# A change to a kernel

A Trainium2 kernel in raw Bass. Each change is traced through the code before it is run; then its result is given, and at the end why.

## The inputs

From the reference program:

~~~python
D_MODEL = 2048
BATCH = 1
SEQ = 256
DEPTH = 1
D_INNER_A = 3 * D_MODEL // 2
HEAD_DIM_A = 64
N_HEADS_A = D_INNER_A // HEAD_DIM_A
N_GROUPS_A = 8
HEADS_PER_GROUP = N_HEADS_A // N_GROUPS_A
D_STATE_A = 128
CONV_A = 4
CHUNK = 256
CONV_DIM_A = D_INNER_A + 2 * N_GROUPS_A * D_STATE_A
D_S5 = D_MODEL // 2
S5_GROUP = 16
N_GROUPS_S5 = D_S5 // S5_GROUP
S5_STATE = 64
D_FF = 256 * ((8 * D_MODEL // 3 + 255) // 256)
CONV_FFN = 3
EPS = 1e-6
DT_MIN = 1e-3
DT_MAX = 1e-1
EIG_MAX = -1e-4
IN_COLS = D_INNER_A + CONV_DIM_A + N_HEADS_A + D_S5 + 2 * D_MODEL
kernel_name = "hybrid_ssd_s5_gated_convffn"
~~~

The reference program's inputs, by name, type and shape:

~~~text
x: float32 [1, 256, 2048]
norm_mix_w: float32 [1, 2048]
w_in: float32 [1, 2048, 13360]
conv_a_w: float32 [1, 4, 5120]
conv_a_b: float32 [1, 5120]
dt_bias: float32 [1, 48]
a_log: float32 [1, 48]
d_a: float32 [1, 48]
norm_a_w: float32 [1, 3072]
w_proj_a: float32 [1, 3072, 2048]
s5_lam_re: float32 [1, 64, 64]
s5_lam_im: float32 [1, 64, 64]
s5_log_dt: float32 [1, 64]
s5_b_re: float32 [1, 64, 64, 16]
s5_b_im: float32 [1, 64, 64, 16]
s5_c_re: float32 [1, 64, 16, 64]
s5_c_im: float32 [1, 64, 16, 64]
s5_d: float32 [1, 1024]
w_s5_glu: float32 [1, 1024, 4096]
w_out: float32 [1, 2048, 2048]
norm_ffn_w: float32 [1, 2048]
w_up: float32 [1, 2048, 11264]
conv_ffn_w: float32 [1, 3, 11264]
conv_ffn_b: float32 [1, 11264]
w_down: float32 [1, 5632, 2048]
norm_final_w: float32 [2048]
~~~

## The kernel

This version passes the check below. Parts that the changes do not touch are left out, as marked.

~~~python
import math
from contextlib import ExitStack
import numpy as np
import concourse.bass as bass
from concourse import mybir
F32, F32R, I32 = mybir.dt.float32, mybir.dt.float32r, mybir.dt.int32
ALU, ACTF = mybir.AluOpType, mybir.ActivationFunctionType
ds = bass.ds
P = 128
L = 256
D_MODEL, D_INNER, D_S5, D_FF = 2048, 3072, 1024, 5632
HEADS, GROUPS = 48, 8
HPG = HEADS // GROUPS
HALF = HPG // 2
TPG = D_INNER // GROUPS // P
EPS, EIG_MAX = 1e-6, -1e-4
KT = D_MODEL // P
S5T = 32
RING = 4
UNIT = 4 * 256
ML = L + P
PHASES = {"u0": (1, 4, 1), "dt": (1, 4, 1), "u": (3, 4, 3), "zx": (24, 4, 4), "bc": (8, 4, 4), "gate": (16, 4, 2),
          "proj": (8, 6, 2), "glu": (16, 2, 2), "out": (8, 4, 2), "up": (44, 4, 2), "down": (8, 11, 4)}
UNIT0, GROUP0, N_UNITS, N_ALL = {}, {}, 0, 0
for _n, (_g, _q, _b) in PHASES.items():
    UNIT0[_n], GROUP0[_n] = N_UNITS, N_ALL
    N_UNITS, N_ALL = N_UNITS + _g * _q, N_ALL + _g
PARM = {}
# ... lines 29 to 33 left out
N_PARM = _at
LOG2E, LN2_HI, LN2_LO = 1.4426950408889634, 0.693359375, -2.12194440054690583e-4
MAGIC = 12582912.0
TWO_PI = 6.2831850
class Tally:
    def __init__(self, eng, sem):
        self.eng, self.sem, self.n, self.i, self.per, self.start = eng, sem, 0, None, 0, 0
    def enter(self, i, per, first=0):
        self.i, self.per, self.first, self.start = i, per, first, self.n
    def leave(self, turns):
        assert self.n - self.start == self.per, f"{self.n - self.start} steps in a turn, not {self.per}"
        self.i, self.n = None, self.start + (turns - self.first) * self.per
    def begun(self, ins):
        ins.then_inc(self.sem, 1)
        self.n += 1
    def hold(self, but=0):
        n = self.n - but
        self.eng.wait_ge(self.sem, n if self.i is None else self.i * self.per + (n - self.first * self.per))
    def done(self, ins):
        self.begun(ins)
        self.hold()
def build_program(nc, a, out):
    ctx = ExitStack()
    with ctx:
        base = nc.sbuf_base + -nc.sbuf_base % 64
        room = nc.sbuf_usable_end - base
        K = 1024
        def at(name, shape, dt, off):
            size = 4 * math.prod(shape[1:])
            assert off + size <= room, (name, off, size, room)
            return nc.alloc_sbuf_tensor_at(name, shape, dt, offset=base + off)
# ... lines 65 to 68 left out
        zx = at("zx", [P, 24, 2, L], F32, 80 * K)
# ... lines 70 to 75 left out
        xin = at("xin", [P, KT, L], F32, 152 * K)
        ub = at("ub", [P, 8, L], F32, 168 * K)
        h = at("h", [P, KT, L], F32, 168 * K)
        yb_hl = at("yb_hl", [P, 8, 2 * L], F32R, 181 * K)
        tab = [at("tab0", [P, 2, L], F32, 128 * K), at("tab1", [P, 2, L], F32, 150 * K)]
        ang = at("ang", [P, 2, L], F32, 130 * K)
        rot1 = at("rot1", [P, 2, L], F32, 132 * K)
        rot2 = at("rot2", [P, 2, L], F32, 134 * K)
        st = [[at(f"st{r}{k}", [P, 2, L], F32, int(off * K)) for k, off in enumerate(pair)]
              for r, pair in enumerate(((136, 199), (180.5, 182.5), (184.5, 186.5), (188.5, 190.5)))]
        bz = at("bz", [P, 2, P], F32, 138 * K)
        sx = at("sx", [P, 2, L], F32, 139 * K)
        ubs = at("ubs", [P, L], F32, 141 * K)
        cz = at("cz", [P, 4, 2, 32], F32, 142 * K)
        cfold = at("cfold", [P, 2, S5T, 16], F32, 143 * K)
        iota = at("iota", [P, L], F32, 147 * K)
        angm = at("angm", [P, 2, L], F32, 148 * K)
        s5in = at("s5in", [P, 3, S5T], F32, 125 * K)
        craw = at("craw", [P, 2, S5T, 16], F32, 112 * K)
        ctmp = at("ctmp", [P, 2, S5T, 16], F32, 116 * K)
        s5p = at("s5p", [P, 21, S5T], F32, 120 * K)
        s5i = at("s5i", [P, S5T], I32, 123 * K)
        iotai = at("iotai", [P, L], I32, 124 * K)
        xsq = at("xsq", [P, 4, 4, L], F32, 48 * K)
        W = 176 * K
        dec = [at(f"dec{k}", [P, HALF, ML], F32, W + k * 4608) for k in range(2)]
        xst = at("xst", [P, TPG, L], F32, W + 9216)
        xtok = at("xtok", [P, 2, HPG * 64], F32, W + 12288)
        cbm = at("cbm", [P, ML], F32, W + 15360)
        mask = at("mask", [P, ML], F32, W + 16896)
        mask_in = at("mask_in", [P, ML], F32, W + 18432)
        ident = at("ident", [P, P], F32, W + 19968)
        dtt = at("dtt", [P, 2, HEADS], F32, W + 20480)
        dtw = at("dtw", [P, 7, L], F32, W)
        ncz = at("ncz", [P, 4, 32], F32, W + 20864)
        ubx = at("ubx", [P, L], F32, W)
        C = W + 21 * K
        hw = at("hw", [P, 2, L], F32, 189 * K)
        hsum = at("hsum", [P, 2, L], F32, C)
        tsum = at("tsum", [P, 2, L], F32, C + 2048)
        bst = at("bst", [P, L], F32, C + 2048)
        cpad = at("cpad", [P, 2, L + 4], F32, C + 4096)
        parm = at("parm", [P, N_PARM], F32, C + 6208)
        rs = at("rs", [P, L], F32, C + 8832)
        sq = at("sq", [P, 2, L], F32, 185 * K)
        sqacc = at("sqacc", [P, 2, L], F32, 187 * K)
        ones = at("ones", [P, P], F32, C + 9856)
        s5k = at("s5k", [P, 2, S5T], F32, C + 10368)
        dtp = at("dtp", [P, 3], F32, C + 10624)
        scr = nc.dram_tensor("decay_rows", (HEADS, L), F32).ap()
        psum = ctx.enter_context(nc.psum_tensor("psum", [P, 8, 512], F32))
        BU = [psum[:, 6:8, 0:L], psum[:, 4:6, L:2 * L]]
        YS5 = psum[:, 5, 0:L]
        CB, XP = psum[:, 4, 0:ML], [psum[:, 5, 0:ML], psum[:, 6, 0:ML]]
        YY = [psum[:, 7, 0:L], psum[:, 7, L:2 * L], psum[:, 4, 0:L]]
        NS = psum[:, 7, 0:L]
        DTT = psum[:, 5, 0:2 * HEADS].rearrange("p (s h) -> p s h", s=2)
        def sem(name):
            return ctx.enter_context(nc.semaphore(name))
        x_in, w_in, b_in = [[sem(f"{n}{k}") for k in range(4)] for n in ("x_in", "w_in", "b_in")]
        parm_in, s5_in, h_in, out_done, scr_w = map(sem, ("parm_in", "s5_in", "h_in", "out_done", "scr_w"))
        dec_in = [sem("dec_in0"), sem("dec_in1")]
        hi_ready, lo_ready, unit_used, hsum_ready, sum_ready = map(
            sem, ("hi_ready", "lo_ready", "unit_used", "hsum_ready", "sum_ready"))
        dve_step, act_step, pool_step, const_ready = map(sem, ("dve_step", "act_step", "pool_step", "const_ready"))
        c_in = sem("c_in")
        xsq_sum, xwhi_ready, xwlo_ready, hw_ready, hwhi_ready, hwlo_ready = map(
            sem, ("xsq_sum", "xwhi_ready", "xwlo_ready", "hw_ready", "hwhi_ready", "hwlo_ready"))
        xsq_ready, sq_ready, sqacc_ready, ns_ready, rs_ready, v_ready, vhi_ready, vlo_ready = map(
            sem, ("xsq_ready", "sq_ready", "sqacc_ready", "ns_ready", "rs_ready", "v_ready", "vhi_ready", "vlo_ready"))
        dtp_in, dt_in, dt_exp, dt_row, dt_T, dt_v = map(sem, ("dtp_in", "dt_in", "dt_exp", "dt_row", "dt_T", "dt_v"))
        s5_square, s5_inv, s5p_ready, u_ready, iota_ready, angm_ready = map(
            sem, ("s5_square", "s5_inv", "s5p_ready", "u_ready", "iota_ready", "angm_ready"))
        ubs_ready, ncz_ready, bu_used, modulus_ready, ubx_in = map(
            sem, ("ubs_ready", "ncz_ready", "bu_used", "modulus_ready", "ubx_in"))
        th_ready, sincos, bu_ready, ang_ready, tab_ready, x5_ready, y5_ready, cz_ready, y5_out, y5_gelu, y5_hi, y5_lo = map(
            sem, ("th_ready", "sincos", "bu_ready", "ang_ready", "tab_ready", "x5_ready", "y5_ready", "cz_ready",
                  "y5_out", "y5_gelu", "y5_hi", "y5_lo"))
        tap_ready = sem("tap_ready")
        z_done, conv_done, xbc_done, staged, cb_ready, xp_ready, scan_ready, exp_ready, m_ready, y_ready = map(
            sem, ("z_done", "conv_done", "xbc_done", "staged", "cb_ready", "xp_ready", "scan_ready", "exp_ready",
                  "m_ready", "y_ready"))
        ns_free = sem("ns_free")
        ysum_ready, yz_ready, ysq_ready, yns_ready, yrs_ready, yv_ready, yhi_ready, ylo_ready = map(
            sem, ("ysum_ready", "yz_ready", "ysq_ready", "yns_ready", "yrs_ready", "yv_ready", "yhi_ready", "ylo_ready"))
        ga_sig, gb_sig, glu_sig, m_sum, m_hi, m_lo, conv2_done, silu2_done, f_sum, f_hi, f_lo = map(
            sem, ("ga_sig", "gb_sig", "glu_sig", "m_sum", "m_hi", "m_lo", "conv2_done", "silu2_done", "f_sum",
                  "f_hi", "f_lo"))
        block = ctx.enter_context(nc.Block())
        def col(name, n):
            return parm[:, ds(n + PARM[name], 1)]
        def sums(g, half):
            b = 2 * (g % 2)
            return psum[:, b:b + 2, half * L:half * L + L]
        @block.sync
        def _(sp):
            for c in range(4):
                sp.dma_start(xin[:, 4 * c:4 * c + 4, :], a["x"][:, 4 * c:4 * c + 4, :]).then_inc(x_in[c], 16)
                if c == 0:
                    sp.dma_start(parm[:, :], a["parm"]).then_inc(parm_in, 16)
                sp.dma_start(raw[:, c, :], a["w_u"][c]).then_inc(w_in[c], 16)
                if c == 0:
                    sp.dma_start(s5in[:, :, :], a["s5_lam"]).then_inc(s5_in, 16)
            sp.dma_start(dtp[0:HEADS, 0:2], a["dtp"]).then_inc(dtp_in, 16)
            sp.dma_start(craw[:, :, :, :], a["s5_c"]).then_inc(c_in, 16)
            for name in list(PHASES)[1:]:
                groups, quads, per = PHASES[name]
                with sp.Fori(0, groups // per) as i:
                    for j in range(per * quads):
                        n = UNIT0[name] + j
                        sp.wait_ge(lo_ready, i * (per * quads) + (n - RING + 1))
                        first = 4 if name == "u" else 0
                        sp.dma_start(raw[:, n % RING, :],
                                     a["w_" + name][ds(i * (per * quads) + (first + j), 1), :, :]
                                     .rearrange("o p n -> (o p) n")).then_inc(w_in[n % RING], 16)
            for c in range(4):
                sp.wait_ge(v_ready, 4 + c + 1)
                sp.dma_start(out[:, 4 * c:4 * c + 4, :], vn[:, 4 * c:4 * c + 4, :]).then_inc(out_done, 16)
            sp.wait_ge(out_done, 64)
        @block.gpsimd
        def _(pool):
            step = Tally(pool, pool_step)
            G = nc.gpsimd
            nc.gpsimd.memset(ones[:, :], 1.0).then_inc(const_ready, 1)
            step.done(nc.gpsimd.memset(bz[:, :, :], 0.0))
            def load_b(blk, r):
                for k, at_r in ((0, r), (1, r ^ 2)):
                    for g in range(2):
                        row = 32 * at_r + 16 * g
                        pool.dma_start(bz[row:row + 16, k, 64 * g:64 * g + 64],
                                       a["s5_b"][ds(blk * 8 + (2 * r + g), 1), :, k, :]
                                       .rearrange("o c n -> (o c) n")).then_inc(b_in[r], 16)
            def swap_u(blk):
                for to, frm in ((0, 64), (64, 0)):
                    pool.dma_start(ubx[to:to + 64, :], ub[frm:frm + 64, ds(blk, 1), :]
                                   .rearrange("p o n -> p (o n)")).then_inc(ubx_in, 16)
            def load_decay(g, half):
                rows = scr[ds(g * HPG + half * HALF, HALF), :]
                for lo, off in ((0, 0), (P, L)):
                    pool.dma_start(dec[half][:, :, off:off + L - lo],
                                   rows[:, lo:L].rearrange("(o h) n -> o h n", o=1).to_broadcast([P, HALF, L - lo])
                                   ).then_inc(dec_in[half], 16)
            for r in range(4):
# ... lines 219 to 232 left out
            def both(to, x, c, y, op0, op1):
                step.done(G.tensor_scalar(s5p[:, 20, :], x, c, None, op0))
                step.done(G.tensor_tensor(to, s5p[:, 20, :], y, op1))
            def horner(to, x, coefs):
                step.done(G.tensor_scalar(to, x, coefs[0], None, ALU.mult))
                for c in coefs[1:]:
                    both(to, to, c, x, ALU.add, ALU.mult)
            def mul(to, x, y, op=ALU.mult):
                step.done(G.tensor_tensor(to, x, y, op))
# ... lines 242 to 244 left out
            pool.wait_ge(const_ready, 10)
            G.tensor_copy(iota[:, :], iotai[:, :]).then_inc(iota_ready, 1)
            step.done(G.tensor_scalar(s[0], s5in[:, 0, :], EIG_MAX, None, ALU.min))
            mul(s[14], s[0], s[0])
# ... lines 249 to 267 left out
            for _ in range(8):
                both(s[8], s[8], 2.0, s[8], ALU.add, ALU.mult)
            G.tensor_scalar(modulus, s[8], 1.0, None, ALU.add).then_inc(modulus_ready, 1)
            pool.wait_ge(modulus_ready, 1)
            pool.wait_ge(sincos, 2)
            both(s[11], s[10], 2.0, s[10], ALU.mult, ALU.mult)
            mul(s[12], modulus, s[11])
            mul(s[12], s[8], s[12], ALU.subtract)
            mul(s[13], modulus, s[9])
            pool.wait_ge(dt_row, 1)
            pool.dma_start(scr[:, :], dtw[0:HEADS, 5, :]).then_inc(scr_w, 16)
            pool.wait_ge(s5_inv, 1)
            mul(s[16], s[12], s[0])
            mul(s[17], s[13], lam_im)
            mul(s[16], s[16], s[17], ALU.add)
            mul(s[16], s[16], s[15])
            mul(s[18], s[13], s[0])
            mul(s[19], s[12], lam_im)
            mul(s[18], s[18], s[19], ALU.subtract)
            mul(s[18], s[18], s[15])
            def wide(k):
                return s5p[:, k:k + 1, :].rearrange("p o j -> p j o").to_broadcast([P, S5T, 16])
            cr, ci, t0, t1 = craw[:, 0], craw[:, 1], ctmp[:, 0], ctmp[:, 1]
            pool.wait_ge(c_in, 16)
            mul(t0, cr, wide(16))
            mul(t1, ci, wide(18))
            mul(cfold[:, 0], t0, t1, ALU.subtract)
            mul(t0, cr, wide(18))
            mul(t1, ci, wide(16))
            step.done(G.tensor_scalar(t0, t0, -1.0, None, ALU.mult))
            G.tensor_tensor(cfold[:, 1], t0, t1, ALU.subtract).then_inc(s5p_ready, 1)
            def fill_c(blk):
                for g in range(2):
                    rows, at_g = slice(64 * g, 64 * g + 64), slice(16 * g, 16 * g + 16)
                    G.tensor_copy(cz[rows, :, :, at_g], cfold[rows, :, ds(blk * 4, 4), :]
                                  .rearrange("p c r n -> p r c n")).then_inc(cz_ready, 1)
                    pool.wait_ge(cz_ready, blk * 2 + (g + 1))
            pool.wait_ge(u_ready, 1)
            swap_u(0)
            pool.wait_ge(s5p_ready, 1)
            fill_c(0)
            pool.wait_ge(u_ready, 4)
            with pool.Fori(0, 7) as i:
                pool.wait_ge(bu_ready, i * 2 + 1)
                load_b(i + 1, 0)
                load_b(i + 1, 1)
                pool.wait_ge(bu_ready, i * 2 + 2)
                G.tensor_copy(ubs[:, :], ub[:, ds(i + 1, 1), :].rearrange("p o n -> p (o n)")).then_inc(ubs_ready, 1)
                swap_u(i + 1)
                load_b(i + 1, 2)
                load_b(i + 1, 3)
                pool.wait_ge(y5_ready, i + 1)
                fill_c(i + 1)
            pool.wait_ge(scr_w, 16)
            pool.wait_ge(dt_v, 1)
            pool.wait_ge(bu_ready, 16)
            load_decay(0, 0)
            pool.wait_ge(y5_ready, 8)
            load_decay(0, 1)
            with pool.Fori(0, GROUPS - 1) as i:
                for half in range(2):
                    pool.wait_ge(y_ready, i * 2 + (half + 1))
                    load_decay(i + 1, half)
            pool.wait_ge(unit_used, UNIT0["out"])
            pool.dma_start(h[:, :, :], a["x"]).then_inc(h_in, 16)
            for n in range(2):
                pool.wait_ge(ns_ready, n + 1)
                pool.wait_ge(sum_ready, GROUP0["out" if n == 0 else "down"])
                nc.gpsimd.memset(sqacc[:, :, :], 0.0).then_inc(sqacc_ready, 1)
                with pool.Fori(0, 8 - n) as i:
                    pool.wait_ge(sqacc_ready, i + (9 * n + 1))
                    pool.wait_ge(sq_ready, i + (8 * n + 1))
                    nc.gpsimd.tensor_tensor(sqacc[:, :, :], sqacc[:, :, :], sq[:, :, :],
                                            ALU.add).then_inc(sqacc_ready, 1)
        @block.scalar
        def _(act):
            step = Tally(act, act_step)
            fn = nc.scalar.activation
            def split_hi(n, ahead=0):
                s = n % RING
                act.wait_ge(w_in[s], ahead * (16 // RING) + 16 * (n // RING + 1))
                if n >= RING:
                    act.wait_ge(unit_used, ahead + (n - RING + 1))
                fn(whi[:, s, :], raw[:, s, :], ACTF.Copy).then_inc(hi_ready, 1)
            def take_hsum(g, end, gi=0, ui=0):
                act.wait_ge(unit_used, ui + end)
                if g:
                    act.wait_ge(sum_ready, gi + g)
                tiles = slice(0, 1 if g == GROUP0["dt"] else 2)
                fn(hsum[:, tiles, :], sums(g, 1)[:, tiles, :], ACTF.Copy).then_inc(hsum_ready, 1)
            def root(count, to, nth):
                fn(rs[:, :], NS, ACTF.Ln, bias=EPS, scale=1.0 / count).then_inc(ns_free, 1)
                act.wait_ge(ns_free, nth)
                fn(rs[:, :], rs[:, :], ACTF.Exp, scale=-0.5).then_inc(to, 1)
            def phase(name):
                groups, quads, per = PHASES[name]
                return groups // per, per, quads, UNIT0[name], GROUP0[name]
            def squares(c):
                act.wait_ge(x_in[c], 16)
                fn(xsq[:, c], xin[:, 4 * c:4 * c + 4, :], ACTF.Square).then_inc(xsq_ready, 1)
            def weighed_hi(c):
                act.wait_ge(x_in[c], 16)
                for k in range(4 * c, 4 * c + 4):
                    ins = fn(nw[:, k, 0:L], xin[:, k, :], ACTF.Identity, scale=col("norm_mix", k))
                ins.then_inc(xwhi_ready, 1)
# ... lines 373 to 382 left out
            def group_hsum(name, i, r):
                _, per, quads, u0, g0 = phase(name)
                take_hsum(g0 + r, u0 + (r + 1) * quads, i * per, i * (per * quads))
            def normed_hi(c):
                act.wait_ge(v_ready, c + 1)
                fn(act16[:, 4 * c:4 * c + 4, 0:L], xin[:, 4 * c:4 * c + 4, :], ACTF.Copy).then_inc(vhi_ready, 1)
# ... lines 389 to 411 left out
            def angles(tile):
                f = s5k[:, 0, ds(tile, 1)]
                step.begun(fn(ang[:, 0, :], iota[:, :], ACTF.Identity, scale=f))
                step.done(fn(ang[:, 1, :], iota[:, :], ACTF.Identity, scale=f, bias=0.25))
                fn(angm[:, :, :], ang[:, :, :], ACTF.Identity, bias=MAGIC).then_inc(angm_ready, 1)
            def sines(k, count):
                act.wait_ge(ang_ready, count)
                fn(tab[k][:, :, :], ang[:, :, :], ACTF.Sin, scale=-TWO_PI).then_inc(tab_ready, 1)
            def group_tap(name, i, r):
# ... lines 421 to 425 left out
                for t in range(2):
                    if name == "zx":
                        to, q = zx[:, ds(i * 4 + (r - 1 + t), 1), 1, :], i * 4 + (r - 1 + t)
                    else:
                        to, q = bc[:, ds(i * 4 + r, 1), t, :], i * 8 + (24 + 2 * r + t)
                    ins = fn(to.rearrange("p o n -> p (o n)"), cpad[:, t, 3:3 + L], ACTF.Identity,
                             scale=col("conv_a_w", q * 4 + 3), bias=col("conv_a_b", q))
                ins.then_inc(tap_ready, 1)
            def group_silu(name, i, r):
# ... lines 435 to 441 left out
                elif name == "zx":
# ... lines 443 to 445 left out
                    fn(to, to, ACTF.Silu).then_inc(xbc_done, 1)
                else:
                    act.wait_ge(conv_done, i * per + (12 + r + 1))
                    to = bc[:, ds(i * 4 + r, 1), :, :].rearrange("p o c n -> p (o c) n")
                    fn(to, to, ACTF.Silu).then_inc(xbc_done, 1)
            def minus_c(blk, start):
                if start:
                    act.wait_ge(s5p_ready, 1)
                else:
                    act.wait_ge(y5_ready, blk)
                for g in range(2):
                    rows = slice(64 * g, 64 * g + 64)
                    fn(ncz[rows, :, 16 * g:16 * g + 16], cfold[rows, 0, ds(blk * 4, 4), :], ACTF.Copy,
                       scale=-1.0).then_inc(ncz_ready, 1)
            def mixer_turn(name, i, blk, prev):
                _, per, quads, u0, g0 = phase(name)
                start = prev[0] == "u"
                for r in range(per):
                    def hi(j):
                        split_hi(u0 + r * quads + j + RING, i * (per * quads))
                    before = (name, i, r - 1) if r else prev
                    last = name == "bc" and i == 1 and r == per - 1
                    group_hsum(*before)
# ... lines 469 to 481 left out
                    hi(3)
            act.wait_ge(u_ready, 1)
            fn(ubs[:, :], ub[:, 0, :], ACTF.Copy).then_inc(ubs_ready, 1)
            act.wait_ge(iota_ready, 1)
            act.wait_ge(th_ready, 1)
            angles(0)
# ... lines 488 to 494 left out
            def group_root(g):
                act.wait_ge(yns_ready, g + 1)
                root(TPG * P, yrs_ready, g + 2)
            def group_hi(g):
                act.wait_ge(yv_ready, g + 1)
                fn(y_hl[:, ds(g * TPG, TPG), 0:L], zx[:, ds(g * TPG, TPG), 1, :], ACTF.Copy).then_inc(yhi_ready, 1)
            def gate_turn(i, prev):
                _, per, quads, u0, g0 = phase("gate")
                def hi(j):
                    split_hi(u0 + j + RING, i * 8)
                def decay(half):
                    act.wait_ge(scan_ready, i * 2 + (half + 1))
                    fn(dec[half][:, :, :], dec[half][:, :, :], ACTF.Exp).then_inc(exp_ready, 1)
                def stage():
                    fn(bst[:, :], bc[:, ds(i, 1), 0, :].rearrange("p o n -> p (o n)"), ACTF.Copy).then_inc(staged, 1)
                    fn(xst[:, :, :], zx[:, ds(i * TPG, TPG), 1, :], ACTF.Copy).then_inc(staged, 1)
                if prev is None:
# ... lines 512 to 525 left out
                    decay(1)
                else:
                    stage()
                    hi(0)
# ... lines 530 to 548 left out
            def proj_turn(i):
                _, per, quads, u0, g0 = phase("proj")
                start = isinstance(i, int)
                for r in range(per):
# ... lines 553 to 563 left out
                    if start and r == 1:
                        fn(ub[:, :, :], ub[:, :, :], ACTF.Gelu_apprx_tanh).then_inc(y5_gelu, 1)
                    take_hsum(g0 + r, u0 + (r + 1) * quads, i * per, i * (per * quads))
                    if start and r == 1:
                        act.wait_ge(y5_gelu, 1)
                        act.wait_ge(ylo_ready, 8)
                        fn(yb_hl[:, :, 0:L], ub[:, :, :], ACTF.Copy).then_inc(y5_hi, 1)
            proj_turn(0)
            with act.Fori(1, 4) as i:
                proj_turn(i)
            def glu_sigmoid(g):
                act.wait_ge(sum_ready, g + (GROUP0["glu"] + 1))
                fn(tsum[:, 1, :], tsum[:, 1, :], ACTF.Sigmoid).then_inc(glu_sig, 1)
            def merged_hi(g):
                act.wait_ge(m_sum, g + 1)
                fn(act16[:, ds(g, 1), 0:L], gates[:, ds(g, 1), :], ACTF.Copy).then_inc(m_hi, 1)
            def glu_turn(i, r, prev):
                _, per, quads, u0, g0 = phase("glu")
                to = gates[:, ds(i * 2 + (16 + r), 1), :]
                fn(to, to, ACTF.Sigmoid).then_inc(gb_sig, 1)
                split_hi(u0 + r * 2 + RING, i * 4)
                if prev is not None:
                    glu_sigmoid(prev)
                split_hi(u0 + r * 2 + 1 + RING, i * 4)
                if prev is not None:
                    merged_hi(prev)
                take_hsum(g0 + r, u0 + (r + 1) * 2, i * 2, i * 4)
# ... lines 591 to 597 left out
            def weighed_h_hi(g):
                act.wait_ge(hw_ready, g + 1)
                act.nop(nofuse=True)
                fn(nw[:, ds(g * 2, 2), 0:L], hw[:, :, :], ACTF.Copy).then_inc(hwhi_ready, 1)
            def residual_phase(name, n, i, r, prev=None, last=False):
                groups, quads, per = PHASES[name]
                u0, g0 = UNIT0[name], GROUP0[name]
                for j in range(quads):
                    if not (last and r == per - 1 and j >= quads - RING):
                        split_hi(u0 + r * quads + j + RING, i * (per * quads))
                    if prev is not None and j == 1:
                        weighed_h_hi(prev)
                take_hsum(g0 + r, u0 + (r + 1) * quads, i * per, i * (per * quads))
                act.wait_ge(sum_ready, i * per + (g0 + r + 1))
                act.wait_ge(sqacc_ready, i * per + (9 * n + r + 1))
                fn(sq[:, :, :], h[:, ds(i * (2 * per) + 2 * r, 2), :], ACTF.Square).then_inc(sq_ready, 1)
# ... lines 614 to 619 left out
            def ff_silu(g):
                act.wait_ge(conv2_done, g + 1)
                fn(tsum[:, 0, :], tsum[:, 0, :], ACTF.Silu).then_inc(silu2_done, 1)
            def ff_hi(g, skip=0):
                act.wait_ge(f_sum, g + 1)
                fn(ff[:, ds(g + skip, 1), 0:L], tsum[:, 0:1, :], ACTF.Copy).then_inc(f_hi, 1)
            def up_turn(i, r, prev, skip=0):
                _, per, quads, u0, g0 = phase("up")
                for j in range(4):
                    split_hi(u0 + r * 4 + j + RING, i * 8)
                    if prev is not None and j == 0:
                        ff_silu(prev)
                    if prev is not None and j == 2:
                        ff_hi(prev, skip)
                    if prev is None and j == 2:
                        act.wait_ge(ns_ready, 2)
                        root(D_MODEL, rs_ready, GROUPS + 2)
                take_hsum(g0 + r, u0 + (r + 1) * 4, i * 2, i * 8)
# ... lines 638 to 655 left out
        def _(dve):
            step = Tally(dve, dve_step)
            V = nc.vector
            def split_lo(n, ahead=0):
                s = n % RING
                dve.wait_ge(hi_ready, ahead + (n + 1))
                V.tensor_tensor(wlo[:, s, :], raw[:, s, :], whi[:, s, :], ALU.subtract).then_inc(lo_ready, 1)
            def add_halves(to, g, gi=0):
                dve.wait_ge(hsum_ready, gi + (g + 1))
                tiles = slice(0, 1 if g == GROUP0["dt"] else 2)
                V.tensor_tensor(to, sums(g, 0)[:, tiles, :], hsum[:, tiles, :], ALU.add).then_inc(sum_ready, 1)
            def wide_rs(n):
                return rs[:, :].rearrange("p (o n) -> p o n", o=1).to_broadcast([P, n, L])
            def horner(to, x, coefs):
                step.done(V.tensor_scalar(to, x, coefs[0], None, ALU.mult))
                for c in coefs[1:]:
                    step.done(V.scalar_tensor_tensor(to, to, c, x, ALU.add, ALU.mult))
            def mul(to, x, y, op=ALU.mult):
                step.done(V.tensor_tensor(to, x, y, op))
            def weighed_lo(c):
                dve.wait_ge(xwhi_ready, c + 1)
                for k in range(4 * c, 4 * c + 4):
                    ins = V.scalar_tensor_tensor(nw[:, k, L:2 * L], xin[:, k, :], col("norm_mix", k), nw[:, k, 0:L],
                                                 ALU.mult, ALU.subtract)
                ins.then_inc(xwlo_ready, 1)
# ... lines 681 to 693 left out
            def dt_inputs():
                dve.wait_ge(sum_ready, GROUP0["dt"] + 1)
                dve.wait_ge(rs_ready, 1)
                mul(tsum[:, 0, :], tsum[:, 0, :], rs[:, :])
                dve.wait_ge(dtp_in, 16)
                step.done(V.tensor_scalar(d[0], tsum[0:HEADS, 0, :], dtp[0:HEADS, 0:1], None, ALU.add))
                V.scalar_tensor_tensor(d[1], d[0], -1.0, d[0], ALU.mult, ALU.min).then_inc(dt_in, 1)
            def dt_quotient():
                dve.wait_ge(dt_exp, 2)
                step.done(V.tensor_scalar(d[3], d[2], 2.0, None, ALU.add))
                step.done(V.reciprocal(d[3], d[3]))
                mul(d[3], d[3], d[2])
                mul(d[4], d[3], d[3])
            def dt_series():
                horner(d[5], d[4], [1.0 / k for k in (13, 11, 9, 7, 5, 3)])
            def dt_rows():
                step.done(V.scalar_tensor_tensor(d[5], d[5], 1.0, d[3], ALU.add, ALU.mult))
                step.done(V.tensor_scalar(d[0], d[0], 0.0, None, ALU.max))
                step.done(V.scalar_tensor_tensor(d[6], d[5], 2.0, d[0], ALU.mult, ALU.add))
                V.tensor_scalar(d[5], d[6], dtp[0:HEADS, 2:3], -1.0, ALU.mult, ALU.mult).then_inc(dt_row, 1)
            def normed(c):
                for k in range(4 * c, 4 * c + 4):
                    ins = V.scalar_tensor_tensor(xin[:, k, :], xin[:, k, :], col("norm_mix", k), rs[:, :],
                                                 ALU.mult, ALU.mult)
                ins.then_inc(v_ready, 1)
            def normed_lo(c):
                dve.wait_ge(vhi_ready, c + 1)
                k = slice(4 * c, 4 * c + 4)
                V.tensor_tensor(act16[:, k, L:2 * L], xin[:, k, :], act16[:, k, 0:L], ALU.subtract).then_inc(vlo_ready, 1)
            def u_group(r):
                return GROUP0["u"] + r - 1 if r else GROUP0["u0"]
            def u_sums(r):
                add_halves(ub[:, 2 * r:2 * r + 2, :], u_group(r))
            def u_scaled(r):
                dve.wait_ge(sum_ready, u_group(r) + 1)
                to = ub[:, 2 * r:2 * r + 2, :]
                V.tensor_tensor(to, to, wide_rs(2), ALU.mult).then_inc(u_ready, 1)
            def lo(j):
                split_lo(UNIT0["u"] + j)
# ... lines 733 to 767 left out
            def phase(name):
                groups, quads, per = PHASES[name]
                return groups // per, per, quads, UNIT0[name], GROUP0[name]
            sin2, cos2 = [[tab[b][:, k:k + 1, :].to_broadcast([P, 2, L]) for b in range(2)] for k in range(2)]
            def s5_fractions(count):
                dve.wait_ge(angm_ready, count)
                V.scalar_tensor_tensor(ang[:, :, :], angm[:, :, :], MAGIC, ang[:, :, :], ALU.subtract,
                                       ALU.subtract).then_inc(ang_ready, 1)
            def s5_turn_back(r, count, half, first):
                if not first:
                    dve.wait_ge(x5_ready, count - 1)
                dve.wait_ge(tab_ready, count)
                dve.wait_ge(bu_ready, half)
                V.tensor_tensor(rot1[:, :, :], BU[r % 2], cos2[r % 2], ALU.mult)
                step.begun(V.tensor_tensor(rot2[:, :, :], BU[r % 2], sin2[r % 2], ALU.mult))
            def s5_inputs():
                step.hold()
                V.tensor_tensor(sx[:, 0, :], rot1[:, 0, :], rot2[:, 1, :], ALU.add).then_inc(bu_used, 1)
                step.begun(V.tensor_tensor(sx[:, 1, :], rot1[:, 1, :], rot2[:, 0, :], ALU.subtract))
            def s5_scan(tile):
                step.hold()
                m = s5k[:, 1, ds(tile, 1)].to_broadcast([P, L])
                for k in range(2):
                    step.begun(V.tensor_tensor_scan(sx[:, k, :], m, sx[:, k, :], 0.0, ALU.mult, ALU.add))
            def s5_turn_on(r):
                step.hold()
                V.tensor_tensor(st[r][0][:, :, :], sx[:, :, :], cos2[r % 2], ALU.mult)
                V.tensor_tensor(st[r][1][:, :, :], sx[:, :, :], sin2[r % 2], ALU.mult).then_inc(x5_ready, 1)
            def conv_pair(to, tile, taps, w, b, ready, tap_done=False):
                for k in range(taps - (2 if tap_done else 1), -1, -1):
                    off = 3 - (taps - 1) + k
                    for t in range(2):
                        src, q = cpad[:, t, off:off + L], tile + t
                        if k == taps - 1:
                            ins = V.tensor_scalar(to[t], src, col(w, q * taps + k), col(b, q), ALU.mult, ALU.add)
                        else:
                            if not (tap_done and k == taps - 2):
                                step.hold(but=1)
# ... lines 806 to 809 left out
            def s5_out(blk):
                dve.wait_ge(y5_ready, blk + 1)
                to = ub[:, ds(blk, 1), :].rearrange("p o n -> p (o n)")
                V.scalar_tensor_tensor(to, to, col("s5_d", blk), YS5, ALU.mult, ALU.add).then_inc(y5_out, 1)
            def group_sums(name, i, r):
                _, per, quads, u0, g0 = phase(name)
                if name == "u":
                    u_sums(3)
                elif name == "zx" and r % 2 == 0:
                    add_halves(zx[:, ds(i * 4 + r, 2), 0, :], g0 + r, i * per)
                else:
                    add_halves(cpad[:, :, 3:3 + L], g0 + r, i * per)
            def group_conv(name, i, r):
# ... lines 823 to 827 left out
                if name == "zx":
                    dve.wait_ge(tap_ready, i * 2 + (r // 2 + 1))
                else:
                    dve.wait_ge(tap_ready, i * per + (12 + r + 1))
                if name == "zx":
                    to = [zx[:, ds(i * 4 + (r - 1 + t), 1), 1, :].rearrange("p o n -> p (o n)") for t in range(2)]
                    conv_pair(to, i * 4 + (r - 1), 4, "conv_a_w", "conv_a_b", conv_done, True)
                else:
                    to = [bc[:, ds(i * 4 + r, 1), t, :].rearrange("p o n -> p (o n)") for t in range(2)]
                    conv_pair(to, i * 8 + (24 + 2 * r), 4, "conv_a_w", "conv_a_b", conv_done, True)
            def cpad_free(name, i, r):
                if name == "bc":
                    dve.wait_ge(conv_done, i * 4 + (12 + r + 1))
                elif name == "zx" and r % 2:
                    dve.wait_ge(conv_done, i * 2 + (r // 2 + 1))
            def mixer_turn(name, i, blk, prev):
                _, per, quads, u0, g0 = phase(name)
                start = prev[0] == "u"
                for r in range(per):
                    def lo(j):
                        split_lo(u0 + r * quads + j + RING, i * (per * quads))
                    before = (name, i, r - 1) if r else prev
                    last = name == "bc" and i == 1 and r == per - 1
                    tile = blk * 4 + r
# ... lines 852 to 870 left out
            V.tensor_copy(dtt[:, :, :], DTT).then_inc(dt_v, 1)
            dve.wait_ge(modulus_ready, 1)
            mixer_turn("zx", 0, 0, ("u", 0, 2))
            with dve.Fori(1, 6) as i:
# ... lines 875 to 879 left out
            def group_norm(g):
                dve.wait_ge(yrs_ready, g + 1)
                for k in range(TPG):
                    x = zx[:, ds(g * TPG + k, 1), 1, :].rearrange("p o n -> p (o n)")
                    ins = V.scalar_tensor_tensor(x, x, col("norm_a", g * TPG + k), rs[:, :], ALU.mult, ALU.mult)
                ins.then_inc(yv_ready, 1)
            def group_lo(g):
                q = ds(g * TPG, TPG)
                dve.wait_ge(yhi_ready, g + 1)
                V.tensor_tensor(y_hl[:, q, L:2 * L], zx[:, q, 1, :], y_hl[:, q, 0:L],
                                ALU.subtract).then_inc(ylo_ready, 1)
            def gate_turn(i, prev):
                _, per, quads, u0, g0 = phase("gate")
                def lo(j):
                    split_lo(u0 + j + RING, i * 8)
                def scan(half):
                    dve.wait_ge(dec_in[half], i * 32 + 32)
                    for k in range(HALF):
                        ins = V.tensor_tensor_scan(dec[half][:, k, :], dec[half][:, k, :], mask[:, :], 0.0,
                                                   ALU.add, ALU.mult)
                    ins.then_inc(scan_ready, 1)
                def blocks(half):
                    dve.wait_ge(exp_ready, i * 2 + (half + 1))
                    V.tensor_tensor(dec[half][:, :, :], dec[half][:, :, :],
                                    cbm[:, :].rearrange("p (o n) -> p o n", o=1).to_broadcast([P, HALF, ML]),
                                    ALU.mult).then_inc(m_ready, 1)
                def tokens():
                    dve.wait_ge(cb_ready, i + 1)
                    V.tensor_tensor(cbm[:, :], CB, mask_in[:, :], ALU.mult)
                    dve.wait_ge(xp_ready, i + 1)
                    for k in range(2):
                        ins = V.tensor_tensor(
                            xtok[:, k, :].rearrange("p (h n) -> p h n", h=HPG),
                            XP[k].rearrange("p (h n) -> p h n", h=HPG),
                            dtt[:, k, ds(i * HPG, HPG)].rearrange("p (h o) -> p h o", o=1).to_broadcast([P, HPG, 64]),
                            ALU.mult)
                    step.done(ins)
                if prev is None:
# ... lines 918 to 929 left out
                    blocks(1)
                else:
                    scan(0)
                    lo(0)
# ... lines 934 to 983 left out
            dve.wait_ge(y5_hi, 1)
            V.tensor_tensor(yb_hl[:, :, L:2 * L], ub[:, :, :], yb_hl[:, :, 0:L], ALU.subtract).then_inc(y5_lo, 1)
            with dve.Fori(1, 4) as i:
                step.enter(i, 2, 1)
                proj_turn(i)
                step.leave(4)
            def merge(g):
                gb, ga = gates[:, ds(g + 16, 1), :], gates[:, ds(g, 1), :]
                dve.wait_ge(glu_sig, g + 1)
                mul(tsum[:, 0, :], tsum[:, 0, :], tsum[:, 1, :])
                mul(tsum[:, 0:1, :], tsum[:, 0:1, :], gb)
                V.tensor_tensor(ga, ga, tsum[:, 0:1, :], ALU.add).then_inc(m_sum, 1)
            def merged_lo(g):
                dve.wait_ge(m_hi, g + 1)
                to = act16[:, ds(g, 1), :]
                V.tensor_tensor(to[:, :, L:2 * L], gates[:, ds(g, 1), :], to[:, :, 0:L], ALU.subtract).then_inc(m_lo, 1)
            def glu_turn(i, r, prev):
                _, per, quads, u0, g0 = phase("glu")
                split_lo(u0 + r * 2 + RING, i * 4)
                if prev is not None:
                    merge(prev)
                split_lo(u0 + r * 2 + 1 + RING, i * 4)
                if prev is not None:
                    merged_lo(prev)
                add_halves(tsum[:, :, :], g0 + r, i * 2)
# ... lines 1009 to 1017 left out
            def weigh_h(g):
                if not (isinstance(g, int) and g == 0):
                    dve.wait_ge(hwlo_ready, g)
                dve.wait_ge(sum_ready, g + (GROUP0["out"] + 1))
                for t in range(2):
                    ins = V.tensor_scalar(hw[:, t, :], h[:, ds(g * 2 + t, 1), :].rearrange("p o n -> p (o n)"),
                                          col("norm_ffn", g * 2 + t), None, ALU.mult)
                ins.then_inc(hw_ready, 1)
            def weigh_out(g):
                dve.wait_ge(sum_ready, g + (GROUP0["down"] + 1))
                for k in (2 * g, 2 * g + 1):
                    step.begun(V.tensor_scalar(vn[:, k, :], h[:, k, :], col("norm_final", k), None, ALU.mult))
            def weighed_h_lo(g):
                dve.wait_ge(hwhi_ready, g + 1)
                to = nw[:, ds(g * 2, 2), :]
                V.tensor_tensor(to[:, :, L:2 * L], hw[:, :, :], to[:, :, 0:L], ALU.subtract).then_inc(hwlo_ready, 1)
            def residual_phase(name, i, r, prev=None, last=False):
                groups, quads, per = PHASES[name]
                u0, g0 = UNIT0[name], GROUP0[name]
                for j in range(quads):
                    if not (last and r == per - 1 and j >= quads - RING):
                        split_lo(u0 + r * quads + j + RING, i * (per * quads))
                    if prev is not None and j == 0:
                        if name == "out":
                            weigh_h(prev)
                        else:
                            weigh_out(prev)
                    if prev is not None and j == 2 and name == "out":
# ... lines 1046 to 1060 left out
            def ff_product(g):
                dve.wait_ge(silu2_done, g + 1)
                V.tensor_tensor(tsum[:, 0, :], tsum[:, 0, :], tsum[:, 1, :], ALU.mult).then_inc(f_sum, 1)
            def ff_lo(g, skip=0):
                dve.wait_ge(f_hi, g + 1)
                to = ff[:, ds(g + skip, 1), :]
                V.tensor_tensor(to[:, :, L:2 * L], tsum[:, 0:1, :], to[:, :, 0:L], ALU.subtract).then_inc(f_lo, 1)
                dve.wait_ge(f_lo, g + 1)
# ... lines 1069 to 1097 left out
            for i in range(2):
                for r in range(4):
                    residual_phase("down", i, r, prev=i * 4 + r - 1 if i or r else None, last=i == 1)
            weigh_out(7)
            step.hold()
# ... lines 1103 to 1107 left out
        def _(pe):
            mm = nc.tensor.matmul
            def unit(name, r, q, act, i=0):
                groups, quads, per = PHASES[name]
                n, g = UNIT0[name] + r * quads + q, GROUP0[name] + r
                pe.wait_ge(lo_ready, i * (per * quads) + (n + 1))
                if q == 0 and g + (i * per if isinstance(i, int) else 0) >= 2:
                    pe.wait_ge(sum_ready, i * per + (g - 1))
                s, b = n % RING, 2 * (g % 2)
                for k in range(4):
                    row = 4 * q + k
                    x = act[:, row + (KT if name == "down" and row >= KT else 0), :]
                    first, last = q == 0 and k == 0, q == quads - 1 and k == 3
                    tiles = range(1 if name == "dt" else 2)
                    def cols(t):
                        return slice(k * L + t * P, k * L + t * P + P)
                    for t in tiles:
                        mm(psum[:, b + t, :], whi[:, s, cols(t)], x, start=first, stop=False)
                    for t in tiles:
                        ins = mm(psum[:, b + t, L:2 * L], wlo[:, s, cols(t)], x[:, 0:L], start=False, stop=last)
                ins.then_inc(unit_used, 1)
            def ones_sum(parts):
                for k, x in enumerate(parts):
                    ins = mm(NS, ones[:, :], x, start=k == 0, stop=k == len(parts) - 1)
                return ins
            pe.wait_ge(const_ready, 1)
            pe.wait_ge(xsq_ready, 1)
            for k in range(4):
                mm(NS, ones[:, :], xsq[:, 0, k, :], start=k == 0, stop=False)
            for q in range(4):
                pe.wait_ge(xwlo_ready, q + 1)
                unit("u0", 0, q, nw)
            for q in range(4):
                unit("dt", 0, q, nw)
            pe.wait_ge(xsq_sum, 1)
            for k in range(4):
                ins = mm(NS, ones[:, :], xsq[:, 1, k, :], start=False, stop=k == 3)
            ins.then_inc(ns_ready, 1)
            for r in range(3):
                for q in range(4):
                    unit("u", r, q, nw)
            pe.wait_ge(const_ready, 10)
            pe.wait_ge(dt_row, 1)
            for k in range(2):
                ins = nc.tensor.transpose(DTT[:, k, :], dtw[0:HEADS, 6, k * P:k * P + P], ident[0:HEADS, 0:HEADS])
            ins.then_inc(dt_T, 1)
            pe.wait_ge(u_ready, 1)
            def s5_drive(blk, r, first=False):
                pe.wait_ge(ubs_ready, blk + 1)
                if not (first and r == 0):
                    pe.wait_ge(bu_used, blk * 4 + r)
                for j in (r, r + 1):
                    pe.wait_ge(b_in[j], blk * 64 + 64)
                pe.wait_ge(ubx_in, blk * 32 + 32)
                for k, u in enumerate((ubs, ubx)):
                    for j in (r, r + 1):
                        rows = slice(32 * (j ^ 2 * k), 32 * (j ^ 2 * k) + 32)
                        ins = mm(BU[j % 2][:, k, :], bz[rows, k, :], u[rows, :], start=True, stop=True)
                ins.then_inc(bu_ready, 1)
            def s5_products(blk):
                pe.wait_ge(cz_ready, blk * 2 + 2)
                pe.wait_ge(ncz_ready, blk * 2 + 2)
                pe.wait_ge(x5_ready, blk * 4 + 4)
                for k in range(4):
                    for r in range(4):
                        c = ncz[:, r, :] if k == 3 else cz[:, r, (0, 1, 1)[k], :]
                        ins = mm(YS5[32 * r:32 * r + 32], c, st[r][k // 2][:, (0, 1, 0, 1)[k], :], start=k == 0, stop=k == 3)
                ins.then_inc(y5_ready, 1)
            def mixer_turn(name, i, blk, prev):
                for r in range(4):
                    for q in range(4):
                        if prev is None and r == 0:
                            pe.wait_ge(vlo_ready, q + 1)
                        unit(name, r, q, act16, i)
                        if prev is None and r == 0 and q == 0:
                            pe.wait_ge(dt_v, 1)
                        if q == 0 and r % 2 == 0:
                            s5_drive(blk, r, prev is None)
                        if q == 1 and r == 0 and prev is not None:
                            s5_products(prev)
            mixer_turn("zx", 0, 0, None)
            with pe.Fori(1, 6) as i:
                mixer_turn("zx", i, i, i - 1)
            with pe.Fori(0, 2) as i:
                mixer_turn("bc", i, i + 6, i + 5)
            def group_squares(g):
                pe.wait_ge(ysum_ready, g + 1)
                ones_sum([zx[:, ds(g * TPG, 1), 0, :].rearrange("p o n -> p (o n)")]).then_inc(yns_ready, 1)
            def gate_turn(i, prev):
                def heads(half):
                    pe.wait_ge(m_ready, i * 2 + (half + 1))
                    for k in range(HALF):
                        hd = half * HALF + k
                        y = YY[hd // 2][64 * (hd % 2):64 * (hd % 2) + 64]
                        x = slice(64 * hd, 64 * hd + 64)
                        mm(y, xtok[:, 0, x], dec[half][:, k, 0:L], start=True, stop=False)
                        ins = mm(y[:, P:L], xtok[:, 1, x], dec[half][:, k, L:ML], start=False, stop=True)
                    ins.then_inc(y_ready, 1)
                unit("gate", 0, 0, act16, i)
                if prev is not None:
                    unit("gate", 0, 1, act16, i)
                    group_squares(prev)
                else:
                    unit("gate", 0, 1, act16, i)
                    unit("gate", 0, 2, act16, i)
# ... lines 1213 to 1240 left out
            def plain_turn(name, i, src, ready=None, need=None):
                groups, quads, per = PHASES[name]
                for r in range(per):
                    for q in range(quads):
                        if ready is not None and r == 0:
                            pe.wait_ge(ready, need(q))
                        unit(name, r, q, src, i)
                        if name == "proj" and ready is not None and r == 0 and q == 0:
                            group_squares(GROUPS - 1)
                        if name == "up" and ready is not None and r == 0 and q == 2:
                            pe.wait_ge(sqacc_ready, 9)
                            ones_sum([sqacc[:, k, :] for k in range(2)]).then_inc(ns_ready, 1)
# ... lines 1253 to 1262 left out
            for k in range(4):
                if k == 2:
                    pe.wait_ge(sq_ready, 16)
                ins = mm(NS, ones[:, :], (sqacc if k < 2 else sq)[:, k % 2, :], start=k == 0, stop=k == 3)
            ins.then_inc(ns_ready, 1)
    return nc
def _units(w):
    rows, cols = w.shape
    w = w.reshape(rows // 512, 4, P, cols // 256, 256).transpose(3, 0, 2, 1, 4)
    return np.ascontiguousarray(w).reshape(-1, P, UNIT)
def _pairs(x, y, width=P):
    lead = x.shape[:-1]
    x, y = x.reshape(*lead, -1, 1, width), y.reshape(*lead, -1, 1, width)
    return np.concatenate([x, y], axis=-2).reshape(*lead, -1)
def _tiles(v):
    return v.reshape(-1, P).T
def _conv(w):
    return w.reshape(w.shape[0], -1, P).transpose(2, 1, 0).reshape(P, -1)
def kernel(**inputs):
# ... lines 1282 to 1285 left out
    cut = np.cumsum([0, D_INNER, D_INNER, 1024, 1024, HEADS, D_S5, 2 * D_MODEL])
# ... lines 1287 to 1289 left out
    def xbc_order(m):
        return np.concatenate([m[..., :D_INNER], _pairs(m[..., D_INNER:D_INNER + 1024], m[..., D_INNER + 1024:])], axis=-1)
    def halves(m):
        n = m.shape[-1] // 2
        return _pairs(m[..., :n], m[..., n:])
# ... lines 1295 to 1313 left out
    aps = {k: nc.dram_tensor(f"in_{k}", m.shape, mybir.dt.from_np(m.dtype), kind="ExternalInput").ap()
           for k, m in a.items()}
    out = nc.dram_tensor("out", (P, KT, L), F32, kind="ExternalOutput").ap()
# ... lines 1317 to 1321 left out
~~~

## The check

Each version is built for the chip and then run in the instruction-level simulator with its race detector on. The run must end, and the outputs must be finite and agree with the reference within bounds. A version can fail by a data race, a semaphore race, a deadlock, NaN or inf, wrong values, a read of memory that it has not written, or a refusal by the build. The simulator fills memory that was never written with NaN and refuses most reads of bytes that still belong to an earlier tile.

## Change 1, to the kernel above

~~~diff
--- before.py
+++ after.py
@@ -108,6 +108,7 @@
         dtt = at("dtt", [P, 2, HEADS], F32, W + 20480)
         dtw = at("dtw", [P, 7, L], F32, W)
         ncz = at("ncz", [P, 4, 32], F32, W + 20864)
+        ubx0 = at("ubx0", [P, L], F32, 124 * K)
         ubx = at("ubx", [P, L], F32, W)
         C = W + 21 * K
         hw = at("hw", [P, 2, L], F32, 189 * K)
@@ -146,8 +147,8 @@
         dtp_in, dt_in, dt_exp, dt_row, dt_T, dt_v = map(sem, ("dtp_in", "dt_in", "dt_exp", "dt_row", "dt_T", "dt_v"))
         s5_square, s5_inv, s5p_ready, u_ready, iota_ready, angm_ready = map(
             sem, ("s5_square", "s5_inv", "s5p_ready", "u_ready", "iota_ready", "angm_ready"))
-        ubs_ready, ncz_ready, bu_used, modulus_ready, ubx_in = map(
-            sem, ("ubs_ready", "ncz_ready", "bu_used", "modulus_ready", "ubx_in"))
+        ubs_ready, ncz_ready, bu_used, modulus_ready, ubx_in, ubx0_in = map(
+            sem, ("ubs_ready", "ncz_ready", "bu_used", "modulus_ready", "ubx_in", "ubx0_in"))
         th_ready, sincos, bu_ready, ang_ready, tab_ready, x5_ready, y5_ready, cz_ready, y5_out, y5_gelu, y5_hi, y5_lo = map(
             sem, ("th_ready", "sincos", "bu_ready", "ang_ready", "tab_ready", "x5_ready", "y5_ready", "cz_ready",
                   "y5_out", "y5_gelu", "y5_hi", "y5_lo"))
@@ -180,6 +181,11 @@
             sp.dma_start(craw[:, :, :, :], a["s5_c"]).then_inc(c_in, 16)
             for name in list(PHASES)[1:]:
                 groups, quads, per = PHASES[name]
+                if name == "zx":
+                    sp.wait_ge(u_ready, 1)
+                    sp.wait_ge(iota_ready, 1)
+                    for to, frm in ((0, 64), (64, 0)):
+                        sp.dma_start(ubx0[to:to + 64, :], ub[frm:frm + 64, 0, :]).then_inc(ubx_in, 16)
                 with sp.Fori(0, groups // per) as i:
                     for j in range(per * quads):
                         n = UNIT0[name] + j
@@ -302,8 +308,6 @@
                     G.tensor_copy(cz[rows, :, :, at_g], cfold[rows, :, ds(blk * 4, 4), :]
                                   .rearrange("p c r n -> p r c n")).then_inc(cz_ready, 1)
                     pool.wait_ge(cz_ready, blk * 2 + (g + 1))
-            pool.wait_ge(u_ready, 1)
-            swap_u(0)
             pool.wait_ge(s5p_ready, 1)
             fill_c(0)
             pool.wait_ge(u_ready, 4)
@@ -1158,8 +1162,11 @@
                     pe.wait_ge(bu_used, blk * 4 + r)
                 for j in (r, r + 1):
                     pe.wait_ge(b_in[j], blk * 64 + 64)
-                pe.wait_ge(ubx_in, blk * 32 + 32)
-                for k, u in enumerate((ubs, ubx)):
+                if first:
+                    pe.wait_ge(ubx0_in, 32)
+                else:
+                    pe.wait_ge(ubx_in, blk * 32)
+                for k, u in enumerate((ubs, ubx0 if first else ubx)):
                     for j in (r, r + 1):
                         rows = slice(32 * (j ^ 2 * k), 32 * (j ^ 2 * k) + 32)
                         ins = mm(BU[j % 2][:, k, :], bz[rows, k, :], u[rows, :], start=True, stop=True)
~~~

### Trace

1. Hunks in order.
 - Allocation: new `ubx0`, [P, L] fp32, 1 KiB per partition at 124 K.
 - Semaphores: `ubx0_in` is added beside `ubx_in`.
 - Sync queue: before the `zx` loop, waits on `u_ready` and `iota_ready`, then two DMAs from `ub[..., 0, :]` into `ubx0`, each with `.then_inc(ubx_in, 16)`.
 - Pool: `pool.wait_ge(u_ready, 1)` and `swap_u(0)` are removed.
 - Tensor queue, `s5_drive`: with `first`, wait on `ubx0_in` for 32 and read `ubx0`; otherwise wait on `ubx_in` for `blk * 32` and read `ubx`.

2. The allocation. Bytes 124 K to 125 K are also `iotai` (256 int32, 1 KiB), and they lie inside `zx`, which spans 80 K to 128 K. `s5in` starts at 125 K. `s5p` runs from 120 K for 21·32·4 = 2688 bytes, and `s5i` takes 128 bytes at 123 K. One `zx` tile is 2 KiB, so 124 K is tile 22, half 0. The offset lies below many existing ones, so the assertion in `at` holds.
 Does the new DMA overwrite `iotai` while it is still read? The printed reader is `G.tensor_copy(iota[:, :], iotai[:, :]).then_inc(iota_ready, 1)`, and the sync queue waits for `iota_ready` before its DMA. The increment sits on the reader itself, so it fires on completion. That closes the printed `iotai` accesses. Buffers declared in the left-out lines 65 to 75 cannot be checked here.

3. The source `ub`. `u_scaled(0)` writes `ub[:, 0:2, :]` and ends with `.then_inc(u_ready, 1)`. The sync queue's `sp.wait_ge(u_ready, 1)` therefore sees tile 0 scaled. The slice `ub[frm:frm + 64, 0, :]` is [64, 256], as is `ubx0[to:to + 64, :]`. Both are SBUF, partitions come from dim 0 alone, and a plain fp32 copy needs neither a cast nor a transpose, so it suits the sync queue. The two copies cover partitions 0 to 127.

4. Placement of the sync waits. `PHASES` order is `u0`, `dt`, `u`, `zx`, with first units 0, 4, 8 and 20. At the new lines units up to 19 have been issued, so the loads of `u0`, `dt` and `u` do not depend on these waits.
 Could `u_ready` depend on a `zx` load? `u_scaled(0)` needs `sum_ready` of group `u0` and `rs`, and the norm sum comes after the `dt` units on the tensor queue. None of that uses unit 20. The exact position of `u_scaled(0)` in the vector queue is in left-out lines, so that ordering is not proved. `iota_ready` is raised early on the Pool queue, after `const_ready` reaches 10; its full list of producers is also left out.

5. Which semaphore the new DMAs raise. The added line is `sp.dma_start(ubx0[to:to + 64, :], ub[frm:frm + 64, 0, :]).then_inc(ubx_in, 16)`. Two trips raise `ubx_in` from 0 to 32. The name `ubx0_in` appears in the diff three times: on the left of the `map(sem, ...)` assignment, in its string list, and in `pe.wait_ge(ubx0_in, 32)`. No printed `then_inc` names it.
 Might a left-out line raise it? The diff lists every changed line, and the name does not exist in the earlier version, so no unchanged line can name it. Its value stays at 0.

6. Is the wait reached? The tensor queue runs `mixer_turn("zx", 0, 0, None)`. In it, at r = 0, q = 0, `unit` is issued, then `pe.wait_ge(dt_v, 1)`, then `s5_drive(blk, r, prev is None)` with blk = 0, r = 0 and first true. There `pe.wait_ge(ubs_ready, 1)` can be met by the scalar copy into `ubs`, the `bu_used` wait is skipped, and `b_in[0]` and `b_in[1]` need 64 from the Pool loads. The next line under `if first:` is `pe.wait_ge(ubx0_in, 32)`. With the value at 0 this never passes. No branch avoids it: `prev` is the Python constant `None` in this call.

7. What stops behind it. The first S5 matmuls are never issued, so `.then_inc(bu_ready, 1)` never fires. `s5_turn_back` holds the vector queue on `dve.wait_ge(bu_ready, half)`. Pool, inside `pool.Fori(0, 7)`, holds on `pool.wait_ge(bu_ready, i * 2 + 1)`, which is 1 on the first trip. The tensor queue issues no further `zx` unit, so `unit_used` stops, `split_hi` stops on the ring, and sync stops on `lo_ready`. Nothing outside this set can raise `ubx0_in`.

8. The other half of the mix-up. With `ubx_in` at 32 from sync, block 1 would wait for `blk * 32` = 32, already met before Pool's `swap_u(1)` has landed. For block 7 the wait is 224, while sync's 32 plus six swaps (blocks 1 to 6) also give 224. That would be a wait met by the wrong increments and a read of stale `ubx`, or of the old bytes at W. It is a real second fault, but `Fori(1, 6)` on the tensor queue lies behind the stuck wait, so it is never executed.

9. The Pool removal. The dropped `u_ready` wait is followed later by `pool.wait_ge(u_ready, 4)`, which covers every later read of `ub` by Pool. The removed `swap_u(0)` wrote `ubx` at W, which `dtw` also occupies. `swap_u(1)` comes only after `bu_ready` reaches 2, so dropping the first swap adds no early access there.

10. Operand legality. `ubx0[rows, :]` is a fp32 moving operand of [32, 256], with the same partitions and shape as `ubx[rows, :]`, and its rows start at a multiple of 32. The Trainium skill's TensorE page ties the row tile to the operands' start partitions, and `bz` and `ubx0` use the same rows. No build rule is broken there. The late overwrite of bytes 124 K by `zx` tile 22 belongs to trip 5 and is not reached.

11. Weighing. The certain fault on every schedule is the tensor queue's wait for `ubx0_in` at 32, which no instruction raises. The stale `ubx_in` count is behind it and unreachable. No printed access ahead of the stuck wait is unordered. The forecast is a hang in the first `zx` turn, with the engines waiting on each other.

Verdict before the run: it deadlocks (chance of passing: 2 in 100).

### Result

The version deadlocked.

~~~text
DeadlockException: Deadlock detected!
simulate(): machine quiescent with 37 timeline(s) still parked — deadlock:
  core 0 I-11133: parked on SemWait { wait: SyncWait { sync_type: semaphore, id: 120, ant_name: Some("lo_ready"), wait_mode: sem_ge_reg, wait_value: None, wait_reg: Some("SP_tmp_276") }, receive_overhead_ns: 0 }
  core 0 I-1622: parked on SemWait { wait: SyncWait { sync_type: semaphore, id: 152, ant_name: Some("u_ready"), wait_mode: sem_ge_imm, wait_value: Some(4), wait_reg: None }, receive_overhead_ns: 8 }
  core 0 I-2004: parked on SemWait { wait: SyncWait { sync_type: semaphore, id: 121, ant_name: Some("unit_used"), wait_mode: sem_ge_imm, wait_value: Some(22), wait_reg: None }, receive_overhead_ns: 8 }
  core 0 I-4030: parked on SemWait { wait: SyncWait { sync_type: semaphore, id: 163, ant_name: Some("bu_ready"), wait_mode: sem_ge_imm, wait_value: Some(1), wait_reg: None }, receive_overhead_ns: 7 }
[cut]
~~~

## Trying a fix

Steps 5 and 6 found it. The message is cut before any `ubx0_in` line; the parked `bu_ready` 1 and `unit_used` 22 fit a Tensor queue stopped after unit 20. Pool's park is `u_ready` 4, earlier than step 7 put it. The sync copies must raise `ubx0_in`, which also mends step 8.

~~~diff
--- before.py
+++ after.py
@@ -186,5 +186,5 @@
                     sp.wait_ge(iota_ready, 1)
                     for to, frm in ((0, 64), (64, 0)):
-                        sp.dma_start(ubx0[to:to + 64, :], ub[frm:frm + 64, 0, :]).then_inc(ubx_in, 16)
+                        sp.dma_start(ubx0[to:to + 64, :], ub[frm:frm + 64, 0, :]).then_inc(ubx0_in, 16)
                 with sp.Fori(0, groups // per) as i:
                     for j in range(per * quads):
~~~

Two copies bring `ubx0_in` to 32, so the first `s5_drive` passes. `ubx_in` then counts only Pool's swaps: `swap_u(1)` gives 32 and `swap_u(7)` gives 224, matching `blk * 32`. The remaining risk is space: `ubx0` shares 124 K with `iotai`, ordered by `iota_ready`, and with `zx` tile 22, written in trip 5 after the `bu_ready` waits. Owners of those bytes in left-out lines are the main doubt, and a small one. Chance of passing: 90 in 100.

The patched version passed the check.

The pass confirms that two copies suffice for the wait on `ubx0_in` and that `ubx_in` now fits `blk * 32`. It also removes the forecast's doubt about 124 K for the simulated run; the patched version was not run on a chip. The patch cures the fault with one name: it adds no wait and keeps the moved copies and the separate buffer.

## Why change 1 failed

A `wait_ge` for a value not yet reached can end only through increments on its own semaphore; the rule comes from the code's `wait_ge` and `then_inc` pairs. Before the change `swap_u(0)` raised `ubx_in` and the tensor queue waited on that same name for `blk * 32 + 32`, so each block waited for its own swap. The Trainium skill's page on debugging hangs names unsatisfiable semaphore waits as a cause, so a chip would hang too (not run).

The trace in hindsight. Step 5 decided it: it compared the name incremented with the name awaited, and step 6 showed that the wait is reached.

Step 7 is false in "Pool, inside `pool.Fori(0, 7)`, holds on `pool.wait_ge(bu_ready, i * 2 + 1)`": Pool stops at its wait for `u_ready` at 4, ahead of that loop.

Step 8's second fault counts correctly: 32 plus six swaps is 224, the wait of block 7. The failing run did not reach it, and the patched version does not have it, since there the swaps alone raise `ubx_in`.

Step 4 left the place of `u_scaled(0)` and the producers behind `iota_ready` to left-out lines; the passing run shows that the sync waits can be met.

To carry over. When a change gives a moved transfer its own semaphore, match each new wait with a `then_inc` on that same name, and recount the old semaphore's waits without the moved increments.
